# A change to a kernel

A Trainium2 kernel in Tile. Each change is traced through the code before it is run; then its result is given, and at the end why.

## The inputs

From the reference program:

~~~python
D_MODEL = 2048
BATCH = 1
SEQ = 256
DEPTH = 1
N_HEADS = 16
HEAD_DIM = 128
D_LIN = N_HEADS * HEAD_DIM
CONV_QKV = 4
CHUNK = 64
POOL_WINDOWS = (2, 4, 8, 16)
N_POOL_GROUPS = len(POOL_WINDOWS)
D_POOL = D_MODEL
POOL_GROUP_DIM = D_POOL // N_POOL_GROUPS
D_FF = 5632
CONV_FFN = 3
EPS = 1e-6
D_IN_PROJ = 4 * D_LIN + 2 * N_HEADS + D_POOL + 2 * D_MODEL
kernel_name = "hybrid_gdn_pool_convglu_trunk"
_drawn_inputs = setup_inputs
def setup_inputs(seed: int = 0) -> dict:
    key = jax.random.key(seed)
    ks = jax.random.split(key, 20)
    f32 = jnp.float32
    def nrm(k, shape, scale):
        return jax.random.normal(k, shape, f32) * scale
    def gain(k, shape):
        return 1.0 + 0.02 * jax.random.normal(k, shape, f32)
    x = jax.random.normal(ks[0], (BATCH, SEQ, D_MODEL), f32)
    a_init = jax.random.uniform(ks[4], (DEPTH, N_HEADS), f32, 1.0, 16.0)
    dt = jnp.exp(jax.random.uniform(ks[5], (DEPTH, N_HEADS), f32, np.log(1e-3), np.log(1e-1)))
    dt_bias = dt + jnp.log(-jnp.expm1(-dt))
    return {
        "x": x,
        "norm_mix_w": gain(ks[1], (DEPTH, D_MODEL)),
        "w_in": nrm(ks[2], (DEPTH, D_MODEL, D_IN_PROJ), D_MODEL ** -0.5),
        "conv_qkv_w": nrm(ks[3], (DEPTH, CONV_QKV, 3 * D_LIN), CONV_QKV ** -0.5),
        "a_log": jnp.log(a_init),
        "dt_bias": dt_bias,
        "gdn_norm_w": gain(ks[6], (DEPTH, HEAD_DIM)),
        "pool_w": nrm(ks[7], (DEPTH, N_POOL_GROUPS, POOL_GROUP_DIM, POOL_GROUP_DIM), POOL_GROUP_DIM ** -0.5),
        "pool_scale": gain(ks[8], (DEPTH, D_POOL)),
        "w_out": nrm(ks[9], (DEPTH, D_MODEL, D_MODEL), D_MODEL ** -0.5),
        "norm_ffn_w": gain(ks[10], (DEPTH, D_MODEL)),
        "w_up": nrm(ks[11], (DEPTH, D_MODEL, 2 * D_FF), D_MODEL ** -0.5),
        "conv_ffn_w": nrm(ks[12], (DEPTH, CONV_FFN, D_FF), CONV_FFN ** -0.5),
        "conv_ffn_b": nrm(ks[13], (DEPTH, D_FF), 0.02),
        "w_down": nrm(ks[14], (DEPTH, D_FF, D_MODEL), D_FF ** -0.5),
        "norm_final_w": gain(ks[15], (D_MODEL,)),
    }
def setup_inputs(seed=0):
    import zlib
    import numpy as np
    out = dict(_drawn_inputs(seed))
    spreads = {}
    factors = {'norm_mix_w': 3.73,
     'gdn_norm_w': 26.761,
     'pool_scale': 22.147,
     'norm_ffn_w': 15.191,
     'conv_ffn_b': 21.378,
     'norm_final_w': 7.545}
    for name, (base, spread) in spreads.items():
        noise = np.random.default_rng([zlib.crc32(name.encode()), seed]).standard_normal(out[name].shape)
        drawn = base * np.exp(spread * noise) if base else spread * noise
        out[name] = __import__('jax').numpy.asarray(drawn.astype(out[name].dtype))
    for name, factor in factors.items():
        out[name] = (out[name] * factor).astype(out[name].dtype)
    return out
~~~

## The kernel

This version passes the check below. Parts that the changes do not touch are left out, as marked.

~~~python
from contextlib import ExitStack
import concourse.bass as bass
import concourse.tile as tile
from concourse import bass_utils, mybir
from concourse._compat import with_exitstack
F32 = mybir.dt.float32
F32R = mybir.dt.float32r
I32 = mybir.dt.int32
AF = mybir.ActivationFunctionType
ALU = mybir.AluOpType
P = 128
S = 256
D = 2048
NH = 16
KD = D // P
DFF = 5632
KF = DFF // P
EPS = 1e-6
WINDOWS = (2, 4, 8, 16)
PAD = 16
NB = 128 + PAD + 128
C_Q, C_K, C_V, C_Z = 0, 2048, 4096, 6144
C_B, C_P, C_GA, C_GB = 8192, 8224, 10272, 12320
B0 = 32
NR = P // B0
AHEAD = 3
class Plan:
    SETS = {AF.Silu: "s", AF.Tanh: "st", AF.Exp: "e", AF.Gelu: "g"}
    def __init__(self):
        self.t = dict(PE=0.0, V=0.0, A=0.0, G=0.0, S=0.0)
        self.ready = self.base = 0.0
        self.queue = 2.5
        self.table = "s"
    def at(self, time):
        self.ready = self.base = time
    def run(self, eng, took):
        self.t[eng] = max(self.t[eng], self.ready) + took
        self.at(self.t[eng])
    def dma(self, eng, out):
        n = 4
        for d in out.shape:
            n *= d
        self.t[eng] = max(self.t[eng], self.base) + (0.42 if eng == "S" else 0.1)
        self.queue = max(self.queue, self.t[eng]) + n / (170e3 if out.shape[-1] <= 32 else 380e3)
        self.ready = max(self.ready, self.queue + 2.0)
# ... lines 46 to 74 left out
    def __init__(self, plan, name, eng):
        self.plan, self.name, self.eng = plan, name, eng
    def __getattr__(self, op):
        def call(out, *args, **kw):
            r = getattr(self.eng, op)(out, *args, **kw)
            self.plan.op(self.name, op, out, args, kw)
            return r
        return call
class Engines:
    def __init__(self, plan, nc):
        for name, eng in dict(PE="tensor", V="vector", A="scalar", G="gpsimd", S="sync").items():
            setattr(self, eng, Timed(plan, name, getattr(nc, eng)))
# ... lines 87 to 107 left out
):
# ... lines 109 to 112 left out
    cpool = ctx.enter_context(tc.tile_pool(name="cpool", bufs=1))
    big = ctx.enter_context(tc.tile_pool(name="big", bufs=1))
    wpool = ctx.enter_context(tc.tile_pool(name="wpool", bufs=AHEAD + 1))
    dpool = ctx.enter_context(tc.tile_pool(name="dram", bufs=2, space=bass.MemoryType.DRAM))
    psm = ctx.enter_context(tc.tile_pool(name="psm", bufs=2, space=bass.MemoryType.PSUM))
    psg = ctx.enter_context(tc.tile_pool(name="psg", bufs=2, space=bass.MemoryType.PSUM))
    ctx.enter_context(tc.manual_schedule())
    cnt = [0]
    def nm(s):
        cnt[0] += 1
        return f"{s}_{cnt[0]}"
    def pa(shape=(P, 512)):
        return psg.tile(list(shape), F32, tag="a", name=nm("psa"))
    def pb(shape=(P, 512)):
        return psg.tile(list(shape), F32, tag="b", name=nm("psb"))
    banks = []
    def bank():
        while len(banks) > 1 and not (banks[-2] and banks[-2] <= now["PE"]):
            yield
        banks.append(None)
        return len(banks) - 1
    def both():
        yield "PE"
        pair = []
        for _ in range(2):
            n = yield from bank()
            pair.append((n, pb([P, 2, S])))
        return pair
    def leave(n):
        banks[n] = plan.ready
    held = {}
    def taken_by(tags):
        return any(held.get(tag, 0.0) > now["PE"] + 0.5 for tag in tags)
    def take(*tags):
        while taken_by(tags):
            yield
        held.update((tag, 1e9) for tag in tags)
    def take_now(*tags):
        ready = plan.ready
        until(lambda: not any(held.get(tag, 0.0) == 1e9 for tag in tags))
        plan.at(max([ready] + [held.get(tag, 0.0) for tag in tags]))
        held.update((tag, 1e9) for tag in tags)
    def give(*tags):
        held.update((tag, plan.ready) for tag in tags)
    def pm():
        return psm.tile([P, 2, 512], F32, tag="m", name=nm("psm"))
    BACKLOG = dict(PE=1e9, V=1.6, A=2.0, G=6.0, S=3.0)
    threads = []
    def follow(th, step):
        if isinstance(step, tuple):
            step, th[0] = step
        th[3] = step or th[3]
        threads.sort(key=lambda th: th[:2])
    def spawn(gen, rank=1):
        cnt[0] += 1
        threads.append([rank, cnt[0], gen, None, plan.ready])
        follow(threads[-1], next(gen))
    def side():
# ... lines 171 to 198 left out
        return count
    def until(done):
        while not done():
            if not side():
                now["PE"] += 0.25
    def cols(w, base, nk):
        return [w[c * 256 : (c + 1) * 256, base : base + 512].rearrange("(k p) f -> p k f", p=P)
                for c in range(nk // 2)]
    srcs = []
    for g in range(5):
        for base in (C_K, C_Q, C_V) if g < 4 else ():
            srcs += cols(w_in[0], base + 512 * g, KD)
            if g == 0 and base == C_K:
                srcs += [w_in[0, c * 1024 : (c + 1) * 1024, C_B : C_B + P].rearrange("(k p) f -> p k f", p=P)
                         for c in range(2)]
        if g:
            for base in (C_Z, C_GA, C_P, C_GB):
                srcs += cols(w_in[0], base + 512 * (g - 1), KD)
            srcs += cols(pool_w[0, g - 1], 0, 4)
    outw = [cols(w_out[0], 512 * c, KD) for c in range(4)]
    srcs += outw[0][:6] + outw[1][:6] + outw[0][6:] + outw[1][6:] + outw[2] + outw[3]
    for c in range(DFF // 512):
        srcs += cols(w_up[0], 512 * c, KD) + cols(w_up[0], DFF + 512 * c, KD)
    down = [cols(w_down[0], 512 * c, KF) for c in range(4)]
    srcs += [down[c][kp] for kp in range(KF // 2) for c in range(4)]
# ... lines 224 to 230 left out
    def soon(eng, time):
        return time <= max(now["PE"], now[eng])
    KEPT = 2
    last = []
    def keep(i):
        j = i - (len(srcs) - 4 * KEPT)
        return last[0][:, j] if 0 <= j < 4 * KEPT - 4 else None
    def fetch():
        i = len(raws)
        src = srcs[i]
        raw = wpool.tile(list(src.shape), F32, tag="raw", name=nm("raw"), bufs=4)
        plan.at(free[i - 4] if i >= 4 else 0.0)
        nc.sync.dma_start(raw, src)
        landed.append(plan.ready)
        raws.append(raw)
    def cast():
        i = len(rounded)
        hi = keep(i)
        hi = wpool.tile(list(raws[i].shape), F32R, tag="whi", name=nm("whi")) if hi is None else hi[:, 0]
        plan.at(max(landed[i], now["PE"] if i > AHEAD else 0.0))
        nc.scalar.copy(hi, raws[i])
        cast_at.append(plan.ready)
        rounded.append(hi)
    def split():
        i = len(made)
        raw, hi = raws[i], rounded[i]
        plan.at(max(cast_at[i], now["PE"] if i > AHEAD else 0.0))
        if hi.shape[1] == 8:
            lo = None
            nc.vector.tensor_tensor(hi[:, :, 32:64], raw[:, :, 0:32], hi[:, :, 0:32].bitcast(F32), op=ALU.subtract)
        else:
            lo = keep(i)
            lo = wpool.tile(list(raw.shape), F32R, tag="wlo", name=nm("wlo")) if lo is None else lo[:, 1]
            nc.vector.tensor_tensor(lo, raw, hi.bitcast(F32), op=ALU.subtract)
        free.append(plan.ready)
        made.append((hi, lo))
    def pipeline():
        i = len(made)
        if i < len(rounded) and soon("V", cast_at[i]):
            return split
        i = len(rounded)
        if i < min(len(raws), taken[0] + AHEAD) and soon("A", landed[i]):
            return cast
        i = len(raws)
        if i < min(len(srcs), len(free) + 4) and soon("S", free[i - 4] if i >= 4 else 0.0):
            return fetch
        return None
    def weights():
        n = taken[0]
        taken[0] += 1
        side()
        for done, step in ((raws, fetch), (rounded, cast), (made, split)):
            while len(done) <= n:
                step()
        plan.at(free[n])
        return made[n]
    def gemm_a(lh, ll, nk, steps=None, ps=None, before=None):
        ps = pm() if ps is None else ps
        for c in range(nk // 2) if steps is None else steps:
            if before is not None:
                before(c)
            plan.at(0.0)
            hi, lo = weights()
            for kk in range(2):
                k = 2 * c + kk
                if kk:
                    side()
                for t in range(2):
                    mm(ps[:, t, :], lh(k, t), hi[:, kk, :], start=(k == 0), stop=False)
                    mm(ps[:, t, :], ll(k, t), hi[:, kk, :], start=False, stop=False)
                    mm(ps[:, t, :], lh(k, t), lo[:, kk, :], start=False, stop=(k == nk - 1))
        return ps
    def flip(pool, src, of, rank):
        yield "V", -2
        yield from take("tn")
        b = pool.tile([P, 2, 512], F32, tag="tn", name=nm("tn"))
        nc.vector.transpose(b.rearrange("p t f -> p (t f)"), src.rearrange("p t f -> p (t f)"))
        give(of)
        yield "S"
        d = dpool.tile([512, S], F32, tag="flip", bufs=4, name=nm("flip"))
        dv = d.rearrange("(f i) (t a j) -> a i t f j", i=32, t=2, j=32)
        for a in range(4):
            nc.sync.dma_start(dv[a], b[32 * a : 32 * a + 32].rearrange("p t (f j) -> p t f j", j=32))
        give("tn")
        yield "S", rank
        return d
    def flipped(dst, d):
        nc.sync.dma_start(dst, d.rearrange("(f p) s -> p f s", p=P))
    def flip_back(pool, src, dst, of):
        yield "V"
        yield from take("tn")
        b = pool.tile([P, 4, S], F32, tag="tn", name=nm("tb"))
        nc.vector.transpose(b.rearrange("p h s -> p (h s)"), src.rearrange("p h s -> p (h s)"))
        give(of)
        yield "S"
        d = dpool.tile([S, 512], F32, tag="back", name=nm("back"))
        dv = d.rearrange("(n i) (h a j) -> a i h n j", i=32, h=4, j=32)
        for a in range(4):
            nc.sync.dma_start(dv[a], b[32 * a : 32 * a + 32].rearrange("p h (n j) -> p h n j", j=32))
        give("tn")
        yield "S"
        nc.sync.dma_start(dst.rearrange("p t h d -> p t (h d)"), d.rearrange("(t p) c -> p t c", p=P))
    ones = cpool.tile([P, P], F32, name="ones")
    nc.gpsimd.memset(ones, 1.0)
    ident = cpool.tile([P, P], F32, name="ident")
    nc.gpsimd.affine_select(ident, ones, pattern=[[-1, P]], compare_op=ALU.is_equal, fill=0.0, base=0,
                            channel_multiplier=1)
    epsx = cpool.tile([P, 2], F32, name="epsx")
    nc.gpsimd.memset(epsx, -0.5)
    def mtile(i, shape, dt, name):
        return big.tile(shape, dt, tag=f"m{i}", name=name)
    mix = tc.tile_pool(name="mix", bufs=1)
    mp = mix.__enter__()
    nmrows = mp.tile([KD, P], F32, tag="w1", name="nmrows")
# ... lines 345 to 353 left out
    def run_up(n):
        warm = pa()
        for _ in range(n):
            tc.nc.tensor.matmul(warm[:, 0:P], ones, ones, start=True, stop=True)
    tc.nc.scalar.copy(epsx[:, 0:1], epsx[:, 0:1])
    run_up(6)
    plan.at(nmready)
    nmw = cpool.tile([P, KD], F32, name="nmw")
    pv = pb()
    nc.tensor.transpose(pv[:, :KD], nmrows, ident[:KD, :KD])
    nc.vector.tensor_copy(nmw, pv[:, :KD])
    run_up(3)
    xhl = big.tile([P, KD, 2, S], F32R, tag="xhl", name="xhl")
    xhi, xlo = xhl[:, :, 0, :], xhl[:, :, 1, :]
    turned = []
    def x_turned(k2):
        yield "PE"
        while len(turned) < k2 - 3:
            yield
        n = yield from bank()
        pt = (pa if k2 % 2 else pb)([P, 2, S])
        for kk in range(2):
            k = 2 * k2 + kk
            for t in range(2):
                nc.tensor.transpose(pt[:, kk, t * P : (t + 1) * P], x0[k // 4][0][:, t, (k % 4) * P : (k % 4 + 1) * P],
                                    ident)
        yield "A"
        for kk in range(2):
            k = 2 * k2 + kk
            nc.scalar.activation(xhi[:, k, :], pt[:, kk, :], AF.Copy, scale=nmw[:, k : k + 1])
        yield "V"
        for kk in range(2):
            k = 2 * k2 + kk
            nc.vector.scalar_tensor_tensor(xlo[:, k, :], pt[:, kk, :], nmw[:, k : k + 1], xhi[:, k, :].bitcast(F32),
                                           op0=ALU.mult, op1=ALU.subtract)
        leave(n)
        turned.append(plan.ready)
    def xh(k, t):
        return xhi[:, k, t * P : (t + 1) * P]
    def xl(k, t):
        return xlo[:, k, t * P : (t + 1) * P]
    NV = 16 + KF
    V_FFN, V_CB = 0, 16
    vec = cpool.tile([P, NV], F32, name="vec")
    cqw = cpool.tile([P, 192], F32, name="cqw")
    cfw = cpool.tile([P, 132], F32, name="cfw")
    alb = cpool.tile([P, NH], F32, name="alb")
    dtb = cpool.tile([P, NH], F32, name="dtb")
    gwb = mp.tile([P, P], F32, name="gwb")
    rs1 = cpool.tile([P, 2], F32, name="rs1")
    rsh = cpool.tile([P, 2], F32, name="rsh")
    mats = mp.tile([P, 5, P], F32, tag="TT", name="mats")
    low, tri, ntri, ntail, top = (mats[:, i, :] for i in range(5))
    idb = mp.tile([P, 8, B0], F32, name="idb")
    bands = mp.tile([P, 4, NB], F32, name="bands")
    id2 = mp.tile([64, 32], F32, name="id2")
    half = mp.tile([P, 2, 1], F32, name="half")
    beta = mp.tile([P, 2, NH], F32, name="beta")
    shift = mp.tile([P, 6, NH], F32, name="shift")
    rund = dpool.tile([NH, S], F32, tag="rund", bufs=1, name="rund")
    def rstd(ssq, rs):
        ms = cpool.tile([P, 2], F32, name=nm("ms"))
        nc.vector.tensor_scalar(ms, ssq, 1.0 / D, EPS, op0=ALU.mult, op1=ALU.add)
        nc.gpsimd.tensor_tensor(rs, ms, epsx, op=ALU.pow)
    normed = []
    def norms():
        ssq4 = cpool.tile([P, 2, 4], F32, tag="ssq4", name="ssq4a")
        for c in range(4):
            for t in range(2):
                yield "A"
                plan.at(max(plan.ready, x0[c][1]))
                junk = cpool.tile([P, 512], F32, tag="sqj", name=nm("junk"))
                nc.scalar.activation(junk, x0[c][0][:, t, :], AF.Square, accum_out=ssq4[:, t, c : c + 1])
        yield "V"
        ssq = cpool.tile([P, 2], F32, name="ssq")
# ... lines 429 to 431 left out
        yield "V"
        nc.vector.tensor_scalar(rsh, rs1, 0.5, None, op0=ALU.mult)
    def vectors():
        yield "A"
        yield from take("w2")
        vrows = mp.tile([NV, P], F32, tag="w2", name="vrows")
        cqrows = mp.tile([96, 2, P], F32, tag="U", bufs=2, name="cqrows")
        cfrows = mp.tile([66, 2, P], F32, tag="U", bufs=2, name="cfrows")
# ... lines 440 to 443 left out
        yield "A"
        for off, n, src in ((V_FFN, 16, norm_ffn_w), (V_CB, KF, conv_ffn_b)):
            nc.scalar.dma_start(vrows[off : off + n, :], src[0].rearrange("(r p) -> r p", p=P))
        nc.scalar.dma_start(cfrows, conv_ffn_w.rearrange("o j (r p) -> (o j r) p", p=P)
                            .rearrange("(a q) p -> q a p", a=2))
# ... lines 449 to 452 left out
        for a in range(2):
            nc.tensor.transpose(pv[:, a * 96 : (a + 1) * 96], cqrows[:, a, :], ident[:96, :96])
        yield "V"
        nc.vector.tensor_copy(cqw, pv[:, :192])
        leave(n)
        yield "PE"
        n = yield from bank()
        pv = pb()
        nc.tensor.transpose(pv[:, :NV], vrows, ident[:NV, :NV])
        yield "V"
        nc.vector.tensor_copy(vec, pv[:, :NV])
        leave(n)
        yield "PE"
        n = yield from bank()
        pv = pb()
        for a in range(2):
            nc.tensor.transpose(pv[:, a * 66 : (a + 1) * 66], cfrows[:, a, :], ident[:66, :66])
        yield "V"
        nc.vector.tensor_copy(cfw, pv[:, :132])
        leave(n)
        give("w2")
    def matrices():
        yield "G"
# ... lines 476 to 480 left out
        nc.gpsimd.memset(tri[0:64, 64:P], 0.0)
        nc.gpsimd.tensor_scalar(ntri, tri, -1.0, None, op0=ALU.mult)
        nc.gpsimd.tensor_copy(ntail, ntri)
        nc.gpsimd.tensor_copy(ntail[0:64, 0:64], low[0:64, 0:64])
        nc.gpsimd.memset(top, 0.0)
        nc.gpsimd.memset(top[0:64], 1.0)
        nc.vector.tensor_tensor(id2, ident[:64, 0:32], ident[:64, 32:64], op=ALU.add)
        yield "G"
        for cq in range(4):
            pr = slice(32 * cq, 32 * cq + 32)
            nc.gpsimd.affine_select(idb[pr], ones[pr, 0:1].unsqueeze(2).to_broadcast([32, 8, B0]),
                                    pattern=[[-1, 8], [1, B0]], compare_op=ALU.is_equal, fill=0.0, base=-8 * cq,
                                    channel_multiplier=0)
        tio = mp.tile([P, PAD], F32, name="tio")
        nc.gpsimd.iota(tio, pattern=[[1, PAD]], base=1, channel_multiplier=0, allow_small_or_imprecise_dtypes=True)
        yield "V"
        icnt = mp.tile([P, 4, PAD], F32, name="icnt")
# ... lines 498 to 515 left out
    def strengths(pba):
        yield "V"
        yield from take("w2")
        bat = mp.tile([64, 2, S], F32, tag="w2", name="bat")
# ... lines 520 to 527 left out
        bas = mp.tile([P, 2, 32], F32, name="bas")
# ... lines 529 to 531 left out
        av = mp.tile([P, 2, NH], F32, name="av")
        nc.vector.tensor_tensor(av, bas[:, :, NH : 2 * NH], dtb.unsqueeze(1).to_broadcast([P, 2, NH]), op=ALU.add)
        na = mp.tile([P, 2, NH], F32, name="na")
# ... lines 535 to 538 left out
        uu = mp.tile([P, 2, NH], F32, name="uu")
        nc.scalar.activation(uu, na, AF.Exp)
        ea = mp.tile([P, NH], F32, name="ea")
# ... lines 542 to 544 left out
        s1 = mp.tile([P, 2, NH], F32, name="s1")
# ... lines 546 to 549 left out
        s2 = mp.tile([P, 2, NH], F32, name="s2")
        nc.vector.tensor_tensor(s2, s1, s1, op=ALU.mult)
        lp = mp.tile([P, 2, NH], F32, name="lp")
# ... lines 553 to 562 left out
        glog = mp.tile([P, 2, NH], F32, name="glog")
# ... lines 564 to 577 left out
        runs = mp.tile([NH, S], F32, tag="cd", name="runs")
# ... lines 579 to 584 left out
    def evict(ps):
        until(lambda: normed)
        plan.at(now["PE"])
        take_now("ev")
        e = mp.tile([P, 2, 512], F32, tag="ev", bufs=1, name=nm("ev"))
        for t in range(2):
            nc.scalar.activation(e[:, t, :], ps[:, t, :], AF.Copy, scale=rs1[:, t : t + 1])
        return e
    def conv_silu(d, kind, g, dst):
# ... lines 594 to 596 left out
        y = mp.tile([P, 4, S], F32, tag="cy", bufs=1, name=nm("cy"))
        def w(f, j):
            r = j * 48 + kind * 16 + 4 * g + f
            return cqw[:, r : r + 1]
# ... lines 601 to 619 left out
        for d, src in ((dec1, dec0[:, :, P:S]), (dec0[:, :, 0:P], dec0[:, :, 0:P])):
# ... lines 621 to 631 left out
    def gdn(g, kq, vts, dec0, dec1, res):
        ga0 = mp.tile([P, 4, 512], F32, tag="ga0", name=nm("ga0"))
        ga1 = mp.tile([P, 4, 256], F32, tag="ga1", name=nm("ga1"))
        ssk = mp.tile([P, 2, 4], F32, tag="ssk", name=nm("ssk"))
        nk = mp.tile([P, 2, 4], F32, tag="nk", name=nm("nk"))
        sj = mp.tile([P, 2, 4], F32, tag="sj", name=nm("sj"))
        for h in range(4):
# ... lines 639 to 644 left out
            jk = mp.tile([P, P], F32, tag="jk", name=nm("jk"))
# ... lines 646 to 662 left out
        pnt = mp.tile([P, 2, 4], F32, tag="pnt", name=nm("pnt"))
        spawn(query_squares(kq, pnt), g)
        def lt(h, t):
            return ga0[:, h, 0:P] if t == 0 else ga1[:, h, 0:P]
        cd = mp.tile([P, 2, 2, 2, B0], F32, tag="cd", name=nm("cd"))
# ... lines 668 to 674 left out
        cdd = dpool.tile([8, P, B0], F32, tag="cdd", name=nm("cdd"))
        nc.sync.dma_start(cdd.rearrange("q p i -> p q i"), cd.rearrange("p a t i c -> p (a t i) c"))
        yield "S"
        lb = mp.tile([P, B0, B0], F32, tag="T", name=nm("lb"))
# ... lines 679 to 681 left out
        so = mp.tile([P, 2, 4], F32, tag="so", name=nm("so"))
        tb = mp.tile([P, 8, B0], F32, tag="tb", name=nm("tb"))
        tmp = mp.tile([P, 8, B0], F32, tag="tmp", name=nm("tmp"))
# ... lines 685 to 692 left out
        tbd = dpool.tile([32, 4, 8 * B0], F32, tag="tbd", name=nm("tbd"))
# ... lines 694 to 696 left out
        tct = mp.tile([P, 8, B0], F32, tag="tct", name=nm("tct"))
        nc.sync.dma_start(tct, tbd.rearrange("(q r) a (c i) -> q (r a c) i", q=8, i=B0).rearrange("q p i -> p q i"))
        yield "G"
        Ta = mp.tile([P, 8, P], F32, tag="T", name=nm("T"))
        TTa = mp.tile([P, 8, P], F32, tag="TT", name=nm("TT"))
# ... lines 702 to 707 left out
        tcm = mp.tile([P, 8, B0], F32, tag="tcm", name=nm("tcm"))
        nc.vector.transpose(tcm.rearrange("p q c -> p (q c)"), tct.rearrange("p q c -> p (q c)"))
        for tc_, dst in ((tcm, Ta), (tct, TTa)):
            yield "A"
            for r in range(NR):
                rs = slice(B0 * r, B0 * (r + 1))
                nc.scalar.copy(dst[rs, :, rs], tc_[rs])
        probs = [(t, i) for t in range(2) for i in range(2)]
        T = [Ta[:, 4 * hp : 4 * hp + 4].rearrange("p (t i) c -> p t i c", t=2) for hp in range(2)]
        TT = [TTa[:, 4 * hp : 4 * hp + 4].rearrange("p (t i) c -> p t i c", t=2) for hp in range(2)]
        pairs = [(slice(o, o + 32), slice(o + 32, o + 64)) for o in (0, 64)]
        U = []
        yield "PE"
# ... lines 721 to 727 left out
        for pu in pus:
            yield "A"
            u = mp.tile([P, 2, 2, 32], F32, tag="U", bufs=2, name=nm("U"))
            for lo, up in pairs:
                nc.scalar.copy(u[up], pu[up])
            U.append(u)
        plan.at(max(plan.ready, vts[1]))
        for t in range(2):
            yield "A"
            for h in range(4):
                nc.scalar.activation(vt[:, t, h, :], vt[:, t, h, :], AF.Copy, scale=nk[:, t, h : h + 1])
        yield "PE"
        px = []
# ... lines 741 to 746 left out
        for hp in range(2):
            yield "V"
            for lo, up in pairs:
                nc.vector.tensor_scalar(T[hp][up, :, :, lo], px[hp][up], -1.0, None, op0=ALU.mult)
                nc.vector.transpose(TT[hp][lo, :, :, up], T[hp][up, :, :, lo])
        lo, up = slice(0, 64), slice(64, 128)
        U = []
        yield "PE"
# ... lines 755 to 760 left out
        for pu in pus:
            yield "A"
            u = mp.tile([P, 2, 2, 64], F32, tag="U", bufs=2, name=nm("U"))
            nc.scalar.copy(u[up], pu[up])
            U.append(u)
        yield "PE"
# ... lines 767 to 773 left out
        for hp in range(2):
            nc.vector.tensor_scalar(TT[hp][lo, :, :, up], px[hp][lo], -1.0, None, op0=ALU.mult)
        yield "PE"
        w1 = mp.tile([P, 4, P], F32, tag="w1", name=nm("w1"))
        w2 = mp.tile([P, 4, P], F32, tag="w2", name=nm("w2"))
# ... lines 779 to 781 left out
        yield "A"
        nc.scalar.copy(w1, pw)
        yield "PE"
        pr = pa([P, 4, P])
        for h in range(4):
            mm(pr[:, h, :], ga0[:, h, P : 2 * P], w1[:, h, :], start=True, stop=True)
        yield "V"
        nc.vector.tensor_tensor(vt[:, 1], vt[:, 1], pr, op=ALU.subtract)
        yield "PE"
        pw = pa([P, 4, P])
        for h in range(4):
            mm(pw[:, h, :], TT[h // 2][:, 1, h % 2, :], vt[:, 1, h, :], start=True, stop=True)
        give("vt")
        yield "A"
        nc.scalar.copy(w2, pw)
        yield "PE"
        po = [pa([P, 4, P]) for t in range(2)]
# ... lines 799 to 805 left out
        for t in range(2):
            o = mp.tile([P, 4, P], F32, tag=("w1", "jk3")[t], name=nm("o2"))
            nc.scalar.activation(o, po[t], AF.Square, scale=2 * float(P) ** -0.5)
            o2.append(o)
        yield "V"
        ro = mp.tile([P, 2, 4], F32, tag="ro", name=nm("ro"))
# ... lines 812 to 819 left out
        on = mp.tile([P, 2, 4, P], F32, tag="on", name=nm("on"))
        for t in range(2):
            nc.vector.tensor_tensor(on[:, t], po[t], ro[:, t, :].unsqueeze(2).to_broadcast([P, 4, P]), op=ALU.mult)
        give("heads")
        res.append((on, plan.ready))
    def query_squares(kq, out):
# ... lines 826 to 831 left out
        for h in range(4):
            hs = slice(32 * h, 32 * h + 32)
            mm(pn[hs, :], ones[:, 0:32], q2[:, h, :], start=True, stop=True, skip_group_check=True)
        give("k", "q")
        yield "A"
        qn = mp.tile([P, S], F32, tag="jk2", name=nm("qn"))
        nc.scalar.copy(qn, pn)
        leave(n)
        yield "S"
        qnd = dpool.tile([4, S], F32, tag="qnd", name=nm("qnd"))
# ... lines 842 to 847 left out
    def pooled(e, g, phi, plo):
        pair = yield from both()
        for f2, (n, pt) in enumerate(pair):
            for ff in range(2):
                fs = slice((2 * f2 + ff) * P, (2 * f2 + ff + 1) * P)
                mm(pt[:, ff, P:S], e[:, 1, fs], bands[:, g, P + PAD : NB], start=True, stop=False,
                   skip_group_check=True)
                mm(pt[:, ff, 0 : P + PAD], e[:, 0, fs], bands[:, g, 0 : P + PAD], start=False, stop=True,
                   skip_group_check=True)
        for f2, (n, pt) in enumerate(pair):
            fs = slice(2 * f2, 2 * f2 + 2)
            yield "A"
            nc.scalar.copy(phi[:, fs, :], pt)
            yield "V"
            nc.vector.tensor_tensor(plo[:, fs, :], pt, phi[:, fs, :].bitcast(F32), op=ALU.subtract)
            leave(n)
        give("ev")
    def gate(ps, t2):
        for t in range(2):
            nc.scalar.activation(t2[:, t, :], ps[:, t, :], AF.Tanh, scale=rsh[:, t : t + 1])
    def delta_gate(sz, ta, res):
        yield "V"
        nc.vector.scalar_tensor_tensor(sz, ta, 1.0, sz, op0=ALU.add, op1=ALU.mult)
        give("th")
        yield "V"
        sz4 = sz.rearrange("p t (h d) -> p (t h) d", h=4)
        nc.vector.tensor_tensor(sz4, sz4, gwb.unsqueeze(1).to_broadcast([P, 8, P]), op=ALU.mult)
        while not res:
            yield
        on, ready = res[0]
        plan.at(max(plan.ready, ready))
        yield "V"
        nc.vector.tensor_tensor(sz, on.rearrange("p t h d -> p t (h d)"), sz, op=ALU.mult)
        give("on")
        res.append(plan.ready)
    def mixing(g, sz, ps, psb, tb, res, mh, ml):
        yield "V"
        nc.vector.scalar_tensor_tensor(tb, tb, 1.0, ps, op0=ALU.add, op1=ALU.mult)
        yield "V"
        nc.vector.tensor_tensor(tb, tb, psb.unsqueeze(1).to_broadcast([P, 2, 512]), op=ALU.mult)
        give("psb")
        while len(res) < 2:
            yield
        plan.at(max(plan.ready, res[1]))
        yield "V"
        nc.vector.tensor_tensor(sz, sz, tb, op=ALU.add)
        give("th")
        pair = yield from both()
        for f2, (n, pt) in enumerate(pair):
            for ff in range(2):
                f = 2 * f2 + ff
                for t in range(2):
                    nc.tensor.transpose(pt[:, ff, t * P : (t + 1) * P], sz[:, t, f * P : (f + 1) * P], ident)
        give("sz")
        for f2, (n, pt) in enumerate(pair):
            fs = slice(2 * f2, 2 * f2 + 2)
            yield "A"
            nc.scalar.copy(mh[:, fs, :], pt)
            yield "V"
            nc.vector.tensor_tensor(ml[:, fs, :], pt, mh[:, fs, :].bitcast(F32), op=ALU.subtract)
            leave(n)
    def gates(g):
        ps = gemm_a(xh, xl, KD)
        plan.at(now["PE"])
        take_now("sz")
        sz = mp.tile([P, 2, 512], F32, tag="sz", name=nm("sz"))
        for t in range(2):
            nc.scalar.activation(sz[:, t, :], ps[:, t, :], AF.Silu, scale=rs1[:, t : t + 1])
        ps = gemm_a(xh, xl, KD)
        plan.at(now["PE"])
        take_now("th")
        ta = mp.tile([P, 2, 512], F32, tag="th", name=nm("gate"))
        gate(ps, ta)
        spawn(delta_gate(sz, ta, turns[g]), g)
        e = evict(gemm_a(xh, xl, KD))
        phi = mtile(g, [P, 4, S], F32R, nm("phi"))
        plo = mtile(4 + g, [P, 4, S], F32R, nm("plo"))
        spawn(pooled(e, g, phi, plo), g)
        take_now("psb")
        psb = mp.tile([P, 512], F32, tag="psb", name=nm("psb"))
        nc.scalar.dma_start(psb, pool_scale[0, 512 * g : 512 * g + 512].partition_broadcast(P))
        ps = gemm_a(xh, xl, KD)
        plan.at(now["PE"])
        take_now("th")
        tb = mp.tile([P, 2, 512], F32, tag="th", name=nm("gate"))
        nc.gpsimd.tensor_scalar(psb, psb, 0.5, None, op0=ALU.mult)
        plan.at(now["PE"])
        gate(ps, tb)
        ps = gemm_a(lambda k, t: phi[:, k, t * P : (t + 1) * P], lambda k, t: plo[:, k, t * P : (t + 1) * P], 4)
        mh = mtile(g, [P, 4, S], F32R, f"mhi{g}")
        ml = mtile(4 + g, [P, 4, S], F32R, f"mlo{g}")
        mhi.append(mh)
        mlo.append(ml)
        plan.at(now["PE"])
        spawn(mixing(g, sz, ps, psb, tb, turns[g], mh, ml), g)
    turns = []
    for g in range(4):
# ... lines 945 to 948 left out
        def keys(e, g=g, done=done):
            d = yield from flip(mp, e, "ev", g)
            yield from take("k", "q")
            kq = mp.tile([P, 4, 2, S], F32, tag="kq", bufs=1, name=nm("kq"))
            done.append(kq)
            yield from conv_silu(d, 1, g, kq[:, :, 0, :])
            done.append(plan.ready)
        def queries(e, g=g, done=done):
            d = yield from flip(mp, e, "ev", g)
            while not done:
                yield
            yield from conv_silu(d, 0, g, done[0][:, :, 1, :])
            done.append(plan.ready)
        def heads(g=g, vts=vts, res=res, done=done):
            yield "S"
            yield from take("dec0", "dec1")
            dec0 = mp.tile([P, 4, S], F32, tag="dec0", name=nm("dec0"))
            dec1 = mp.tile([P, 4, P], F32, tag="dec1", name=nm("dec1"))
            yield from decays(g, dec0, dec1)
            while len(done) < 3:
                yield
            plan.at(max(plan.ready, *done[1:]))
            yield "PE"
            yield from take("heads")
            yield from gdn(g, done[0], vts, dec0, dec1, res)
        def values(e, g=g, vts=vts):
            d = yield from flip(mp, e, "ev", g)
            yield from take("vT")
            vT = mp.tile([P, 4, S], F32, tag="vT", bufs=1, name=nm("vT"))
            yield from conv_silu(d, 2, g, vT)
            yield "V"
            yield from take("vt")
            vt = mp.tile([P, 2, 4, P], F32, tag="vt", name=nm("vt"))
            yield from flip_back(mp, vT, vt, "vT")
            vts.append(vt)
            vts.append(plan.ready)
        if g == 0:
            for k2 in range(8):
                plan.at(x0[k2 // 2][1])
                spawn(x_turned(k2), -3)
            def x_next(c):
                until(lambda: len(turned) > c)
                if c == 1:
                    plan.at(x0[0][1])
                    spawn(norms(), -1)
                if c == 2:
                    spawn(vectors(), 0)
                    spawn(matrices(), 1)
            ps = gemm_a(xh, xl, KD, before=x_next)
            pba = pm()[:, 0, :].rearrange("p (a s) -> p a s", a=2)
            for c in range(2):
                hi, lo = weights()
                for kk in range(8):
                    k = 8 * c + kk
                    mm(pba, hi[:, kk, :], xhl[:, k], start=(k == 0), stop=(k == KD - 1))
                side()
            def start(pba=pba, heads=heads):
                yield from strengths(pba)
                yield from heads()
        else:
            ps = gemm_a(xh, xl, KD)
        spawn(keys(evict(ps)), g)
        if g == 0:
            spawn(start(), -1)
        spawn(queries(evict(gemm_a(xh, xl, KD))), g)
        if g:
            spawn(heads(), g)
        spawn(values(evict(gemm_a(xh, xl, KD))), g)
        if g:
            gates(g - 1)
    gates(3)
    def at(tiles):
        return lambda k, t: tiles[k // 4][:, k % 4, t * P : (t + 1) * P]
    early = [gemm_a(at(mhi), at(mlo), KD, range(6))]
    until(lambda: not threads)
    mix.__exit__(None, None, None)
    fp = ctx.enter_context(tc.tile_pool(name="ffn", bufs=1))
    xt = fp.tile([P, 2, D], F32, name="xt")
    for c in range(4):
        cs = slice(c * 512, (c + 1) * 512)
        nc.scalar.dma_start(xt[:, :, cs], x[0, :, cs].rearrange("(t p) d -> p t d", p=P))
    fhl = big.tile([P, KD, 2, S], F32R, tag="xhl", name="fhl")
    fhi, flo = fhl[:, :, 0, :], fhl[:, :, 1, :]
    ssq4 = cpool.tile([P, 2, 4], F32, tag="ssq4", name="ssq4b")
    ssq2 = cpool.tile([P, 2], F32, name="ssq2")
    rs2 = cpool.tile([P, 2], F32, name="rs2")
    early.append(gemm_a(at(mhi), at(mlo), KD, range(6)))
    def residual(c, ps):
        yield "V"
        xs = xt[:, :, c * 512 : (c + 1) * 512]
        nc.vector.tensor_tensor(xs, xs, ps, op=ALU.add)
        yield "A"
        for t in range(2):
            jk = cpool.tile([P, 512], F32, tag="sqj", name=nm("sqj"))
            nc.scalar.activation(jk, xs[:, t, :], AF.Square, accum_out=ssq4[:, t, c : c + 1])
        pair = yield from both()
        for k2, (n, pt) in enumerate(pair):
            for kk in range(2):
                k = 4 * c + 2 * k2 + kk
                for t in range(2):
                    nc.tensor.transpose(pt[:, kk, t * P : (t + 1) * P], xt[:, t, k * P : (k + 1) * P], ident)
        for k2, (n, pt) in enumerate(pair):
            yield "A"
            for kk in range(2):
                k = 4 * c + 2 * k2 + kk
                nw = vec[:, V_FFN + k : V_FFN + k + 1]
                nc.scalar.activation(fhi[:, k, :], pt[:, kk, :], AF.Copy, scale=nw)
            yield "V"
            for kk in range(2):
                k = 4 * c + 2 * k2 + kk
                nw = vec[:, V_FFN + k : V_FFN + k + 1]
                nc.vector.scalar_tensor_tensor(flo[:, k, :], pt[:, kk, :], nw, fhi[:, k, :].bitcast(F32),
                                               op0=ALU.mult, op1=ALU.subtract)
            leave(n)
        if c == 3:
            nc.vector.tensor_reduce(ssq2, ssq4, axis=mybir.AxisListType.X, op=ALU.add)
            rstd(ssq2, rs2)
    for c in range(4):
        if c < 2:
            ps = gemm_a(at(mhi), at(mlo), KD, range(6, 8), early[c])
        else:
            ps = gemm_a(at(mhi), at(mlo), KD)
        plan.at(now["PE"])
        spawn(residual(c, ps), 0)
    def fh(k, t):
        return fhi[:, k, t * P : (t + 1) * P]
    def fl(k, t):
        return flo[:, k, t * P : (t + 1) * P]
    def evicted(ps):
        plan.at(now["PE"])
        take_now("fev")
        e = fp.tile([P, 2, 512], F32, tag="ev", name=nm("fev"))
        for t in range(2):
            nc.scalar.activation(e[:, t, :], ps[:, t, :], AF.Copy, scale=rs2[:, t : t + 1])
        return e
    hhi = []
    hlo = []
    def gated_linear(c, e, done):
        d = yield from flip(fp, e, "fev", 1)
        yield from take("gs")
        gs = fp.tile([P, 4, S], F32, tag="gs", name=nm("gs"))
        flipped(gs, d)
        yield "V"
        yield from take("y")
        y = fp.tile([P, 4, S], F32, tag="y", name=nm("y"))
        for f in range(4):
            yield "V"
            r = 4 * c + f
            nc.vector.tensor_scalar(y[:, f, :], gs[:, f, :], cfw[:, 2 * KF + r : 2 * KF + r + 1],
                                    vec[:, V_CB + r : V_CB + r + 1], op0=ALU.mult, op1=ALU.add)
            for j in (1, 0):
                s = 2 - j
                nc.vector.scalar_tensor_tensor(y[:, f, s:], gs[:, f, : S - s], cfw[:, j * KF + r : j * KF + r + 1],
                                               y[:, f, s:], op0=ALU.mult, op1=ALU.add)
        give("gs")
        yield "A"
        nc.scalar.activation(y, y, AF.Gelu)
        done.append((y, plan.ready))
    def product(c, e, hh, hl, done):
        d = yield from flip(fp, e, "fev", 1)
        yield from take("gs")
        us = fp.tile([P, 4, S], F32, tag="gs", name=nm("us"))
        flipped(us, d)
        while not done:
            yield
        y, ready = done[0]
        plan.at(max(plan.ready, ready))
        yield "V"
        nc.vector.tensor_tensor(y, us, y, op=ALU.mult)
        give("gs")
        yield "A"
        nc.scalar.copy(hh, y)
        yield "V"
        nc.vector.tensor_tensor(hl, y, hh.bitcast(F32), op=ALU.subtract)
        give("y")
    for c in range(DFF // 512):
        e = evicted(gemm_a(fh, fl, KD))
        done = []
        spawn(gated_linear(c, e, done))
        e = evicted(gemm_a(fh, fl, KD))
        if c < 4:
            hh = mtile(c, [P, 4, S], F32R, f"hhi{c}")
            hl = mtile(4 + c, [P, 4, S], F32R, f"hlo{c}")
        else:
            hh = fp.tile([P, 4, S], F32R, name=f"hhi{c}")
            hl = fp.tile([P, 4, S], F32R, name=f"hlo{c}")
        spawn(product(c, e, hh, hl, done))
        hhi.append(hh)
        hlo.append(hl)
    acc = [[pa(), pb()], [pa(), pb()]]
    for c in range(2):
        ps = pm()
        acc.append([ps[:, t, :] for t in range(2)])
    lh, ll = at(hhi), at(hlo)
    def down_part(kp, c, t, hi, lo):
        for kk in range(2):
            k = 2 * kp + kk
            mm(acc[c][t], lh(k, t), hi[:, kk, :], start=(k == 0), stop=False)
            mm(acc[c][t], ll(k, t), hi[:, kk, :], start=False, stop=False)
            mm(acc[c][t], lh(k, t), lo[:, kk, :], start=False, stop=(k == KF - 1))
    ROWS = KF // 2
    nfin = []
    for kp in range(ROWS - KEPT):
# ... lines 1152 to 1157 left out
        if kp == 12:
            until(lambda: not threads)
            last.append(big.tile([P, 4, 2, 2, 512], F32R, tag="xhl", name="last"))
            for n, tag in enumerate(("gs", "y")):
                nfin.append(fp.tile([P, 2, 512], F32, tag=tag, name=f"nfin{n}"))
# ... lines 1163 to 1170 left out
    ssq5 = cpool.tile([P, 2, 4], F32, name="ssq5")
    def added(t, c):
        xs = xt[:, t, c * 512 : (c + 1) * 512]
        nc.vector.tensor_tensor(xs, xs, acc[c][t], op=ALU.add)
        jk = cpool.tile([P, 512], F32, tag="sqj", name=nm("sqj"))
        nc.scalar.activation(jk, xs, AF.Square, accum_out=ssq5[:, t, c : c + 1])
    def weighed(t, c):
        xs = xt[:, t, c * 512 : (c + 1) * 512]
        nc.vector.tensor_tensor(xs, xs, nfin[c // 2][:, c % 2], op=ALU.mult)
    def finish(t):
        rs = cpool.tile([P, 1], F32, name=nm("rs"))
# ... lines 1182 to 1185 left out
        for c in (3, 0, 2, 1):
            xs = xt[:, t, c * 512 : (c + 1) * 512]
            to = out[0, t * P : (t + 1) * P, c * 512 : (c + 1) * 512]
            if c in (0, 1):
                nc.scalar.activation(xs, xs, AF.Copy, scale=rs)
                nc.scalar.dma_start(to, xs)
            elif c == 2:
                nc.vector.tensor_scalar(xs, xs, rs, None, op0=ALU.mult)
                nc.sync.dma_start(to, xs)
            else:
                nc.vector.scalar_tensor_tensor(xs, xs, rs, nfin[1][:, 1], op0=ALU.mult, op1=ALU.mult)
                nc.sync.dma_start(to, xs)
    def turn(c):
        for kp, cc, hi, lo in kept:
            if cc == c:
                down_part(kp, c, 1, hi, lo)
# ... lines 1202 to 1217 left out
_INS = ["x", "norm_mix_w", "w_in", "conv_qkv_w", "a_log", "dt_bias", "gdn_norm_w", "pool_w", "pool_scale",
        "w_out", "norm_ffn_w", "w_up", "conv_ffn_w", "conv_ffn_b", "w_down", "norm_final_w"]
_OUTS = [((1, 256, 2048), "float32")]
def kernel(**inputs):
# ... lines 1222 to 1228 left out
    for name in _INS:
# ... lines 1230 to 1233 left out
        args.append(nc.dram_tensor(f"in_{name}_dram", a.shape, _mybir.dt.from_np(a.dtype), kind="ExternalInput").ap())
    for i, (shape, dtype) in enumerate(_OUTS):
        dt = _mybir.dt.from_np(_np.dtype(dtype))
        args.append(nc.dram_tensor(f"out_{i}_dram", shape, dt, kind="ExternalOutput").ap())
    with _tile.TileContext(nc, schedule_with_timeline_sim=True) as tc:
        kernel_body(tc, *args)
    r = _run(nc, [arrays], core_ids=[0])
    got = tuple(r.results[0][f"out_{i}_dram"] for i in range(len(_OUTS)))
    return got[0]
~~~

## The check

Each version is built for the chip and then run in the instruction-level simulator with its race detector on. The run must end, and the outputs must be finite and agree with the reference within bounds. A version can fail by a data race, a semaphore race, a deadlock, NaN or inf, wrong values, a read of memory that it has not written, or a refusal by the build. The simulator fills memory that was never written with NaN and refuses most reads of bytes that still belong to an earlier tile. Tile gives a tile its slot at its first write; tiles of one tag take their slots in the order in which the code first writes them, while other ready work may be reordered; a deadlock over slots is found when the kernel is built. The race detector takes semaphore waits and drains, with what follows from them, as order. Queue order serves between TensorE's matmuls and transposes, except in the row-tile case below; on another engine it does not order a compute instruction's write after an earlier compute instruction's read, whatever the distance. It also counts as data races, when nothing orders them, two engines on one PSUM bank and 32-partition quadrant, reads included; two matmuls from different row tiles of one tiling mode into one bank and quadrant; and two Pool instructions in which different Q7 cores both read or both write the same 16 partitions, the cores being counted from each operand's start partition. A wait on an engine's compute instruction covers its earlier compute instructions. Most reads of SBUF or PSUM bytes last written under another tensor's name are refused, padding included.

## Change 1, to the kernel above

~~~diff
--- before.py
+++ after.py
@@ -304,8 +304,12 @@
         yield "V", -2
         yield from take("tn")
         b = pool.tile([P, 2, 512], F32, tag="tn", name=nm("tn"))
-        nc.vector.transpose(b.rearrange("p t f -> p (t f)"), src.rearrange("p t f -> p (t f)"))
-        give(of)
+        if of is None:
+            for t in range(2):
+                nc.vector.transpose(b[:, t, :], src[:, t, :])
+        else:
+            nc.vector.transpose(b.rearrange("p t f -> p (t f)"), src.rearrange("p t f -> p (t f)"))
+            give(of)
         yield "S"
         d = dpool.tile([512, S], F32, tag="flip", bufs=4, name=nm("flip"))
         dv = d.rearrange("(f i) (t a j) -> a i t f j", i=32, t=2, j=32)
@@ -892,20 +896,13 @@
         yield "V"
         nc.vector.tensor_tensor(sz, sz, tb, op=ALU.add)
         give("th")
-        pair = yield from both()
-        for f2, (n, pt) in enumerate(pair):
-            for ff in range(2):
-                f = 2 * f2 + ff
-                for t in range(2):
-                    nc.tensor.transpose(pt[:, ff, t * P : (t + 1) * P], sz[:, t, f * P : (f + 1) * P], ident)
-        give("sz")
-        for f2, (n, pt) in enumerate(pair):
-            fs = slice(2 * f2, 2 * f2 + 2)
-            yield "A"
-            nc.scalar.copy(mh[:, fs, :], pt)
-            yield "V"
-            nc.vector.tensor_tensor(ml[:, fs, :], pt, mh[:, fs, :].bitcast(F32), op=ALU.subtract)
-            leave(n)
+        d = yield from flip(mp, sz, "sz", g)
+        raw = ml.bitcast(F32)
+        flipped(raw, d)
+        yield "A"
+        nc.scalar.copy(mh, raw)
+        yield "V"
+        nc.vector.tensor_tensor(ml, raw, mh.bitcast(F32), op=ALU.subtract)
     def gates(g):
         ps = gemm_a(xh, xl, KD)
         plan.at(now["PE"])
@@ -1041,25 +1038,19 @@
         for t in range(2):
             jk = cpool.tile([P, 512], F32, tag="sqj", name=nm("sqj"))
             nc.scalar.activation(jk, xs[:, t, :], AF.Square, accum_out=ssq4[:, t, c : c + 1])
-        pair = yield from both()
-        for k2, (n, pt) in enumerate(pair):
-            for kk in range(2):
-                k = 4 * c + 2 * k2 + kk
-                for t in range(2):
-                    nc.tensor.transpose(pt[:, kk, t * P : (t + 1) * P], xt[:, t, k * P : (k + 1) * P], ident)
-        for k2, (n, pt) in enumerate(pair):
-            yield "A"
-            for kk in range(2):
-                k = 4 * c + 2 * k2 + kk
-                nw = vec[:, V_FFN + k : V_FFN + k + 1]
-                nc.scalar.activation(fhi[:, k, :], pt[:, kk, :], AF.Copy, scale=nw)
-            yield "V"
-            for kk in range(2):
-                k = 4 * c + 2 * k2 + kk
-                nw = vec[:, V_FFN + k : V_FFN + k + 1]
-                nc.vector.scalar_tensor_tensor(flo[:, k, :], pt[:, kk, :], nw, fhi[:, k, :].bitcast(F32),
-                                               op0=ALU.mult, op1=ALU.subtract)
-            leave(n)
+        d = yield from flip(fp, xs, None, 0)
+        ks = slice(4 * c, 4 * c + 4)
+        raw = flo[:, ks, :].bitcast(F32)
+        flipped(raw, d)
+        for k in range(4 * c, 4 * c + 4):
+            if k % 2 == 0:
+                yield "A"
+            nc.scalar.activation(fhi[:, k, :], raw[:, k - 4 * c, :], AF.Copy, scale=vec[:, V_FFN + k : V_FFN + k + 1])
+        for k in range(4 * c, 4 * c + 4):
+            if k % 2 == 0:
+                yield "V"
+            nc.vector.scalar_tensor_tensor(flo[:, k, :], raw[:, k - 4 * c, :], vec[:, V_FFN + k : V_FFN + k + 1],
+                                           fhi[:, k, :].bitcast(F32), op0=ALU.mult, op1=ALU.subtract)
         if c == 3:
             nc.vector.tensor_reduce(ssq2, ssq4, axis=mybir.AxisListType.X, op=ALU.add)
             rstd(ssq2, rs2)
~~~

### Trace

1. The hunks, in order.
- Hunk 1, `flip`: a branch for `of is None` issues two VectorE transposes `b[:, t, :] <- src[:, t, :]` and skips `give(of)`. It touches tag "tn" and, further down, the DRAM tag "flip" (bufs=4).
- Hunk 2, `mixing`: the PE transposes through PSUM tag "b" are replaced by `flip(mp, sz, "sz", g)`. A DMA then writes `raw = ml.bitcast(F32)` (tag `m{4+g}`, F32R, [128, 4, 256]), ScalarE copies into `mh` (tag `m{g}`), and VectorE subtracts in place into `ml`.
- Hunk 3, `residual`: the same route with `flip(fp, xs, None, 0)`. The DMA writes `raw = flo[:, ks, :].bitcast(F32)`, part of `fhl` (tag "xhl", F32R). Pool `fp` gains an earlier "tn" user.

2. Hunk 1, shapes. `xs = xt[:, :, c*512:(c+1)*512]` has a t-step of 2048 elements, so it cannot be merged as `p (t f)`; the branch avoids the merge. Each transpose is [128, 512] fp32, SBUF to SBUF, in 32×32 blocks. The merged form covers 1024 columns, and the block boundary at 512 is a multiple of 32. Both forms therefore leave the same bytes in `b`.

3. Layout of the route. After the block transpose, `b[32a+i, t, 32f+j] = src[32a+j, t, 32f+i]`. The store `dv[a]` puts this at `d[f*32+i, t*128+a*32+j]`, so row is feature and column is token. `flipped` reads `d` as `(f p) s -> p f s`, giving `dst[p, f, s]` = feature `128f+p`, token s. The removed code gave `pt[p, ff, t*128+q] = sz[q, t, f*128+p]`, the same map. For c = 0, k = 0..3 reads `raw[:, 0..3]`; for c = 3, k = 12..15 reads `raw[:, 0..3]` with `vec[:, 12..15]`. The indices agree.

4. Hunk 2, slots. Does the DMA into `ml` take slot `m{4+g}` while `plo` is live? `plo`'s last readers are the pool matmuls of `gemm_a(..., 4)`, all written before `spawn(mixing(...))`. They do not depend on `ml`. Likewise `mh` follows `phi`. The tag "tn" is serialised by `take("tn")` and `give("tn")`, and `give("sz")` now comes from `give(of)` with `of = "sz"`. The removed `both()` and `leave(n)` go together, so no bank entry stays at `None`. The pool PSUM tile `ps` is still released by the first instruction of `mixing`. No slot cycle appears here.

5. Hunk 2, program order against the readers. Is `mh`/`ml` read by a matmul written before its producer? `mixing` now finishes later in program order.
- For g = 3: `early = [gemm_a(at(mhi), at(mlo), KD, range(6))]` covers k = 0..11, tiles 0..2 only, and `until(lambda: not threads)` precedes k = 12..15. That line closes g = 3.
- For g = 2: `mixing(2)` is spawned at the end of `gates(2)`, and the whole of `gates(3)` (four gemms of 8 steps and one of 2, each step calling `side()`) is written before k = 8 is read. No printed line forces completion, and `side` is left out. The margin is wide.

6. Hunk 3, program order. `residual(3)` is spawned, and `gemm_a(fh, fl, KD)` follows at once with no `until`. It reads k = 12, 13 at step c = 6, after 6 steps of 12 matmuls, and k = 14, 15 at step 7. The old path needed add, squares, PE transposes, copy and subtract. The new path adds two VectorE transposes, four stores of 128-byte runs, and a load. `Plan.dma` charges 0.42 per issue on "S", `n / 170e3` for rows of 32, and 2.0 of latency. Each store is 32×1024×4 = 131072 bytes, about 0.77, so four stores come to about 3.1 + 2.0. The load is 524288 / 380e3 ≈ 1.4 + 2.0, behind weight traffic on the same `queue`. That is at least 8.5 added. If the thread has not reached its writes when the gemm writes k = 12, the matmul reads bytes still under `xhl`'s name. Whether `side` advances threads by plan time is in omitted lines, so this stays a possible stale read. `evicted` likewise reads `rs2`, which is written at the end of `residual(3)`.

7. Data order within the new sequences. DMA write of `raw`, ScalarE read, VectorE read and in-place write are all accesses to tracked tiles, and Tile puts semaphores on them. The in-place subtract is elementwise with identical patterns. Both SBUF inputs start at partition 0, so the quadrant rule for two inputs is met. `flo[:, ks, :]` has contiguous runs of 256 elements with a k-step of 512 inside the partition, which is a legal DMA destination. The DMA writes every byte of `raw` under the tile's own name before ScalarE reads it.

8. Space. `fp` already holds "tn" through `gated_linear` and `product`; `mp` through `keys`. No growth.

9. Operand legality of the staging. The Trainium skill, "DMA: Bandwidth & Descriptors", states that a float32r destination always casts and that casts are SWDGE only. The change issues from `nc.sync` with the destination viewed as F32, so source and destination dtypes agree and that rule is avoided. A second question remains. `ml` and `fhl` are declared F32R and are fed to matmuls as F32R (`ll(k, t)`, `xhl`-tag tiles). In the printed passing code every writer of such a tile is an engine instruction with an F32R output: `nc.scalar.copy(hi, ...)`, `tensor_tensor(lo, ...)`, `activation(xhi...)`. `bitcast(F32)` appears there only on inputs. The weights are even staged in a separate F32 `raw` tile before `cast`. The change adds the first writer of an F32R matmul operand whose output is plain, unrounded F32. The subtract overwrites those bytes with a rounded output before any matmul reads them, so the values are sound. A static check over the writers of the tensor would still see the DMA. The Trainium skill does not say whether the build accepts that. This operand is the one new departure from the dtype discipline of the kernel, and it is present on every schedule, in both hunks 2 and 3.

10. Weighing. Layout, slots, space and semaphores close in steps 2 to 4, 7 and 8. Two suspicions stay open. The stale read of step 6 is plausible but depends on how `side` paces the threads, and it would be met only in simulation. The F32 DMA write into F32R matmul operands of step 9 does not depend on the schedule and would be met at build time, before any simulation; no printed line proves the refusal. By order of meeting, the build refusal ranks first and the stale read of `fhl` second. The forecast is a refusal by the build.

Verdict before the run: the build refuses it (chance of passing: 27 in 100).

### Result

The version read memory that it had not written, or went out of bounds.

~~~text
RuntimeError: Attempt to read data for sbuf tensor rs2_6666 (id: 1013) accessed memory that's uninitialized
~~~

## Trying a fix

Step 6 found this: `rs2_6666` is the `rs2` that `evicted` reads as its scale. The first `gemm_a(fh, fl, KD)` ended before `residual(3)` wrote it; the longer `flip` route set it off. A repair must force program order, as `x_next` does; unforced `early` needs it too.

~~~diff
--- before.py
+++ after.py
@@ -904,4 +904,5 @@
         yield "V"
         nc.vector.tensor_tensor(ml, raw, mh.bitcast(F32), op=ALU.subtract)
+        groups_ready.append(g)
     def gates(g):
         ps = gemm_a(xh, xl, KD)
@@ -938,4 +939,5 @@
         plan.at(now["PE"])
         spawn(mixing(g, sz, ps, psb, tb, turns[g], mh, ml), g)
+    groups_ready = []
     turns = []
     for g in range(4):
@@ -1017,5 +1019,6 @@
     def at(tiles):
         return lambda k, t: tiles[k // 4][:, k % 4, t * P : (t + 1) * P]
-    early = [gemm_a(at(mhi), at(mlo), KD, range(6))]
+    early = [gemm_a(at(mhi), at(mlo), KD, range(6),
+                    before=lambda c: until(lambda: c // 2 in groups_ready))]
     until(lambda: not threads)
     mix.__exit__(None, None, None)
@@ -1031,4 +1034,5 @@
     rs2 = cpool.tile([P, 2], F32, name="rs2")
     early.append(gemm_a(at(mhi), at(mlo), KD, range(6)))
+    blocks_ready = []
     def residual(c, ps):
         yield "V"
@@ -1055,4 +1059,5 @@
             nc.vector.tensor_reduce(ssq2, ssq4, axis=mybir.AxisListType.X, op=ALU.add)
             rstd(ssq2, rs2)
+        blocks_ready.append(c)
     for c in range(4):
         if c < 2:
@@ -1114,5 +1119,5 @@
         give("y")
     for c in range(DFF // 512):
-        e = evicted(gemm_a(fh, fl, KD))
+        e = evicted(gemm_a(fh, fl, KD, before=lambda s: until(lambda: s // 2 in blocks_ready)))
         done = []
         spawn(gated_linear(c, e, done))
~~~

Steps 6 and 7 of the first FFN gemm now wait until `residual(3)` has written `fhl` block 3 and then `rs2`, so every matmul and `evicted` follow their writers in program order. The guard on `early` does the same for `mh` and `ml`. No space is added. The new risk is a thread that `until` cannot move, or a later race or wrong value that the stop hid; both look small beside the closed fault. Chance of passing: 82 in 100.

The patched version passed the check.

The run confirms that ordering the first `gemm_a(fh, fl, KD)` and `evicted` behind `residual(3)` cures the `rs2` fault; the patched version was not run on a chip. The guard also holds steps 6 and 7 until `rs2` is written, which their own matmuls do not need but `evicted` does. "unforced `early` needs it too" is unproven: the failing run names no `mh` or `ml`, and no run tested that hunk alone. That guard covers groups 0 to 2; `until(lambda: not threads)` covers group 3.

## Why change 1 failed

The rule comes from the code: `residual` is a spawned generator whose instructions are written only as `side()` advances it, and a read is ordered only after writers already written. The lines of `side` that set the pace are left out, but the message shows that at an `evicted` the write of `rs2` had not been written. The original kernel has no guard at this place either; likely only its shorter PE path protected it.

A second fault lay beside the first. The `flo` subtracts for k = 14, 15 share a segment with `rstd`, with no `yield` between, so they too were written after the matmuls that read them. Those matmuls likely read the DMA's `raw` bytes, which stand under `fhl`'s own name and so draw no refusal. The `before` guard closes that as well.

By the code a chip would be harmed (not run): the first `w_up` chunk would be scaled by leftover SBUF bytes.

The trace in hindsight. Step 6 reached the place and made a sound count of about 8.5 (8.46), but gave `rs2` one line and did not follow it. The printed `evict` opens with `until(lambda: normed)` before reading `rs1`; `evicted` has no such line. `rs2` has no other writer and comes last in the lengthened thread.

Step 10 ranked a build refusal first while admitting "no printed line proves the refusal". Step 9 assumed a static check on writers of F32R tensors that no printed rule states. The build accepted the kernel, and the patched version keeps `raw = flo[:, ks, :].bitcast(F32)`.

Step 6 missed the case in which `flipped(raw, d)` is written and only the subtract is late: `flo` then holds bytes under `fhl`'s name, so the matmul gives wrong values and draws no refusal. Step 7's semaphores cover only accesses written in the right order. Step 9's claim that the subtract overwrites those bytes "before any matmul reads them" is false for `flo` at k = 14, 15 in the first `gemm_a(fh, fl, KD)`.

To carry over. When a change lengthens a spawned generator in a hand-scheduled kernel, list every tile it writes, the last one first, and look for what holds each reader back until that write is emitted: an `until` in the main line, or a wait such as `while not done: yield` in another generator. An unguarded read visible in the code ranks above a build rule that nothing states.
